# A change to a kernel

A Trainium2 kernel in raw Bass. Each change is traced through the code before it is run; then its result is given, and at the end why.

## The inputs

From the reference program:

~~~python
D_MODEL = 1024
BATCH = 1
SEQ = 256
DEPTH = 2
N_MIXERS = 2
N_A_LAYERS = (DEPTH + 1) // 2
N_B_LAYERS = DEPTH // 2
EPS = 1e-6
HG_HEADS = 6
HG_KDIM = 128
HG_VDIM = 128
HG_CHUNK = 64
HG_F = HG_HEADS * HG_KDIM
HG_V = HG_HEADS * HG_VDIM
MLA_HEADS = 6
MLA_Q_LORA = 384
MLA_KV_LORA = 256
MLA_NOPE = 128
MLA_ROPE = 64
MLA_QK = MLA_NOPE + MLA_ROPE
MLA_VDIM = 128
ROPE_THETA = 10000.0
Q_BLOCK = 128
MEM_LEN = 256
MEM_HEADS = 4
MEM_HDIM = 64
MEM_W = MEM_HEADS * MEM_HDIM
MIX_W = 768
OUT_W = MIX_W + MEM_W
HG_IN_W = 2 * HG_F + 2 * HG_V + MEM_W
MLA_IN_W = MLA_Q_LORA + MLA_KV_LORA + MLA_ROPE + MEM_W
D_FF = 2816
CONV_W = 3
DEPTH_2 = 1
CHUNK = 64
D_PLE = 256
D_CONV = 512
CONV_WIDTH = 31
N_HEADS_GLA = 4
D_GLA_K = 256
D_GLA_V = 512
HEAD_K = D_GLA_K // N_HEADS_GLA
HEAD_V = D_GLA_V // N_HEADS_GLA
GATE_RANK = 16
GATE_TAU = 16.0
D_MIX = D_CONV + D_GLA_V
D_IN = 2 * D_CONV + 2 * D_GLA_K + 2 * D_GLA_V + GATE_RANK
_drawn_inputs = setup_inputs
def setup_inputs(seed=0):
    out = dict(first_inputs(seed))
    for name, value in second_inputs(seed + 1).items():
        if name != "x":
            out[name + "_2"] = value
    return out
def setup_inputs(seed=0):
    import zlib
    import numpy as np
    out = dict(_drawn_inputs(seed))
    spreads = {}
    factors = {'mix_norm_g': 3.113,
     'mem_norm_g': 8.0,
     'mem_q_norm_g': 8.0,
     'mem_k_norm_g': 8.0,
     'conv_b': 2.706,
     'hg_out_norm_g': 4.366,
     'mla_qa_norm_g': 8.0,
     'mla_kva_norm_g': 8.0,
     'mla_q_norm_g': 8.0,
     'mla_k_norm_g': 8.0,
     'ffn1_norm_2': 3.646,
     'conv_b_2': 17.719,
     'conv_ln_g_2': 128.215,
     'conv_ln_b_2': 200.0,
     'gate_b_2': 5.132,
     'gla_norm_2': 31.392,
     'ffn2_norm_2': 27.147,
     'ple_norm_2': 200.0,
     'ffn_norm_g': 3.608,
     'mix_norm_2': 3.178,
     'gate_w_up_2': 2.836,
     'p_2': 4.297,
     'ple_w_gate_2': 6.14,
     'ple_w_proj_2': 4.305}
    for name, (base, spread) in spreads.items():
        noise = np.random.default_rng([zlib.crc32(name.encode()), seed]).standard_normal(out[name].shape)
        drawn = base * np.exp(spread * noise) if base else spread * noise
        out[name] = __import__('jax').numpy.asarray(drawn.astype(out[name].dtype))
    for name, factor in factors.items():
        out[name] = (out[name] * factor).astype(out[name].dtype)
    return out
~~~

## The kernel

This version passes the check below. Parts that the changes do not touch are left out, as marked.

~~~python
from contextlib import ExitStack
import numpy as np
import concourse.bass as bass
from concourse import mybir
F32 = mybir.dt.float32
F32R = mybir.dt.float32r
BF16 = mybir.dt.bfloat16
I32 = mybir.dt.int32
U8 = mybir.dt.uint8
ALU = mybir.AluOpType
ACT = mybir.ActivationFunctionType
AX = mybir.AxisListType.X
P = 128
S = 256
T = S // P
D = 1024
KT = D // P
# ... lines 18 to 24 left out
FFN_UNITS = CH + 1
HEADS = 6
HW = HEADS * P
MEM_HEADS, MEM_HD, MEM_W = 4, 64, 256
ROPE, HALF, QK = 64, 32, 192
G_HEADS, G_K = 4, 64
TAPS = 31
# ... lines 32 to 48 left out
U_IN2 = U_FFN2 + FFN_UNITS
U_OUT2 = U_IN2 + 7
# ... lines 51 to 67 left out
MASKS = LEVELS - 1
MU, MX = MASKS * 64, MASKS * 64 + P
NM = MX + P
# ... lines 71 to 80 left out
class Count:
    def __init__(self, sem):
        self.sem, self.n, self.turn, self.per = sem, 0, None, 0
    def inc(self, ins):
        ins.then_inc(self.sem, 1)
        self.n += 1
        return self.n
    def at(self, n):
        return n if self.turn is None else self.turn * self.per + n
# ... lines 90 to 94 left out
def build(nc, stream, vectors, masks, x_in, mem_in, pos_in, ple_in, fin_in, out):
    with ExitStack() as ctx:
# ... lines 97 to 99 left out
        def sem(name):
            if name not in sems:
                sems[name] = ctx.enter_context(nc.semaphore(name))
            return sems[name]
# ... lines 104 to 107 left out
        h_hi = sb("h_hi", [P, KT, S], F32R)
        h_lo = sb("h_lo", [P, KT, S], F32R)
        y_hi = sb("y_hi", [P, KT, S], F32R)
        y_lo = sb("y_lo", [P, KT, S], F32R)
# ... lines 112 to 114 left out
        msk = sb("msk", [P, NM], U8)
        zero = sb("zero", [P, P], BF16)
        trig = sb("trig", [P, 2, T, HALF])
        small = sb("small", [P, 192])
        mk_sq = sb("mk_sq", [P, T, MEM_W])[:, :, :]
        arena = sb("arena", [P, 9984])
        ps = ctx.enter_context(nc.psum_tensor("ps", [P, 8, 512], F32))
        def V(name, i=0, n=1):
            a, w = _cols[name]
            return vec[:, a + i:a + i + n]
# ... lines 125 to 129 left out
        def A(at, *shape):
            return room(arena, at, shape)
# ... lines 132 to 134 left out
        ident, causal, tri, ones = V("ident", 0, P), V("causal", 0, P), V("tri", 0, P), V("ones", 0, P)
# ... lines 136 to 140 left out
        msk_f = A(8192, NM)
        hq, hk = A(0, HEADS, S), A(1536, HEADS, S)
        hD, hR = A(3072, HEADS, S), A(4608, HEADS, S)
        hE = A(6144, HEADS, S)
        hA = A(7680, HEADS * T, P)
        hO = A(9216, HEADS, P)
        hv, qm0 = room(xflat, 0, (T, HW)), room(xflat, 1536, (T, MEM_W))
        ho, hsq, hg = A(3072, T, HW), A(4608, T, HW), A(0, T, HW)
        ma_sq, ma_qT, ma_p, ma_pT = A(4608, T, MEM_W), A(5120, 2, S), A(5632, 8, S), A(7680, 8, S)
        cq, ckv, qm1 = A(0, T, 384), A(768, T, 320), A(1408, T, MEM_W)
        q, kv, krh = A(1920, T, 1152), A(4224, T, 1536), A(7296, T, 384)
        rt = [A(8064 + 384 * i, T, 192) for i in range(4)]
        kr = A(9600, T, ROPE)
        qkT = (A(0, 4, S), A(8064, 4, S))
        mp = (A(9088, 3, P), A(9472, 3, P))
        mpT = (room(kflat, 0, (3, P)), room(vflat, 0, (3, P)))
# ... lines 157 to 166 stand in the diff
        cum = room(vflat, 512, (2, S))
        go, gosq = A(0, T, 512), A(1024, T, 512)
        g_abs = A(8056, T, 256)
        cv, sa, gg = A(0, 3, 512), A(1536, 3, S), A(2304, 3, S)
        fin, proj, sg = A(4096, D), A(5120, T, D), A(0, T, D)
        rings = [sem(f"raw_loaded{i}") for i in range(SLOTS)]
        s_hi, s_lo, s_used = sem("hi_ready"), sem("lo_ready"), sem("unit_used")
        s_evac, s_chain = sem("unit_evacuated"), sem("dve_chain")
        FFNS = ((U_FFN0, "cw0"), (U_FFN1, "cw1"), (U_FFN2, None), (U_FFN3, None))
# ... lines 176 to 181 stand in the diff
        def right(v, m):
            return v.rearrange("p h (b z m) -> p (h b) z m", z=2, m=m)[:, :, 1, :]
        def left(v, m):
            return v.rearrange("p h (b z m) -> p (h b) z m", z=2, m=m)[:, :, 0, :]
# ... lines 186 to 211 left out
            sp.wait_ge(sem("out_stored"), 16 * 2 * T)
        @block.gpsimd
        def _(pool):
            pool.memset(zero[:, :], 0.0).then_inc(sem("zero_set"), 1)
# ... lines 216 to 224 stand in the diff
            def pieces(u, end):
                return u * 3 + -(-end // PIECE)
            def three(o, lh, ll, rh, rl, start, stop):
                pe.matmul(o, lh, rh, start=start, stop=False, skip_group_check=True)
                pe.matmul(o, lh, rl, start=False, stop=False, skip_group_check=True)
                return pe.matmul(o, ll, rh, start=False, stop=stop, skip_group_check=True)
            def full(o, l, r, start=True, stop=True):
                return pe.matmul(o, l, r, start=start, stop=stop, skip_group_check=True)
            def rows(u, c0, n, banks, ah, al, kts=KT, width=NC3, col=0, norm=None):
                s = u % SLOTS
                for k in range(kts):
                    r = slice(k * width + c0, k * width + c0 + n)
                    pe.wait_ge(s_lo, pieces(u, r.stop))
                    if norm is not None:
                        pe.wait_ge(sem("hT_ready"), 4 * norm + k // 2 + 1)
                    for t in range(T):
                        tt = slice(t * P, (t + 1) * P)
                        m = three(ps[:, banks[t], col:col + n], ah[:, k, tt], al[:, k, tt],
                                  w_hi[:, s, r], w_lo[:, s, r], k == 0, k == kts - 1)
                return m
            def cols(u, j, o, norm=None):
                s = u % SLOTS
                for k in range(KT):
                    r = slice(k * NC3 + j * P, k * NC3 + j * P + P)
                    pe.wait_ge(s_lo, pieces(u, r.stop))
                    if norm is not None:
                        pe.wait_ge(sem("hT_ready"), 4 * norm + k // 2 + 1)
                    m = three(o, w_hi[:, s, r], w_lo[:, s, r], h_hi[:, k, :], h_lo[:, k, :], k == 0, k == KT - 1)
                return m
# ... lines 254 to 264 left out
            def kt_major(u, ah, al, ready):
                for k in range(KT):
                    s, e = (u + k // 3) % SLOTS, (k % 3) * D
                    pe.wait_ge(s_lo, pieces(u + k // 3, e + D))
                    ready(k)
                    for t in range(T):
                        tt = slice(t * P, (t + 1) * P)
                        for half in range(2):
                            r = slice(e + half * 512, e + half * 512 + 512)
                            m = three(ps[:, 2 * t + half, :], ah[:, k, tt], al[:, k, tt],
                                      w_hi[:, s, r], w_lo[:, s, r], k == 0, k == KT - 1)
                            if k == KT - 1 and 2 * t + half < 3:
                                m.then_inc(sem("sum_ready"), 1)
                    if k % 3 == 2 or k == KT - 1:
                        m.then_inc(s_used, 1)
            def ffn(i):
# ... lines 281 to 294 left out
                def down(r, j):
# ... lines 296 to 306 left out
                    m.then_inc(s_used, 1)
# ... lines 308 to 311 left out
                m.then_inc(s_used, 1)
# ... lines 313 to 334 left out
            def mem_attention(l):
# ... lines 336 to 362 left out
                for h in range(MEM_HEADS):
                    par, pair = h % 2, h // 2
# ... lines 365 to 414 left out
            for l in range(LEVELS):
# ... lines 416 to 434 left out
                m.then_inc(s_used, 1)
# ... lines 436 to 444 left out
            pe.wait_ge(s_evac, EV[U_G + 1])
            mem_keys(1)
            pe.wait_ge(sem("ho_done"), T)
            for h in range(HEADS):
# ... lines 449 to 451 left out
                if h % 2:
                    m.then_inc(sem("yT_ready"), 1)
            pe.wait_ge(sem("mkT_done"), 2)
            mem_attention(0)
            def y_wait(i):
                return lambda k: pe.wait_ge(sem("y_ready"), KT * i + k + 1)
            kt_major(U_OUT0, y_hi, y_lo, y_wait(0))
# ... lines 459 to 461 left out
            rows(U_MLA, 0, 384, (0, 1), h_hi, h_lo, norm=2).then_inc(s_used, 1)
            rows(U_MLA + 1, 0, 320, (2, 3), h_hi, h_lo).then_inc(s_used, 1)
            rows(U_MLA + 2, 0, MEM_W, (4, 5), h_hi, h_lo).then_inc(s_used, 1)
# ... lines 465 to 473 left out
            pe.wait_ge(s_evac, EV[U_MLA + 2])
            rows(U_UQ, 0, 384, (1, 2), y_hi, y_lo, 3, 768).then_inc(sem("uq_ready"), 1)
            rows(U_UQ, 384, 384, (3, 4), y_hi, y_lo, 3, 768).then_inc(s_used, 1)
            rows(U_UQ + 1, 0, 384, (5, 6), y_hi, y_lo, 3, 384).then_inc(s_used, 1)
            for j, b in enumerate(((7, 0), (1, 2), (3, 4))):
                if j:
                    pe.wait_ge(s_evac, EV[U_UQ])
                m = rows(U_UKV, 512 * j, 512, b, y_hi[:, 3:5, :], y_lo[:, 3:5, :], 2, 1536)
                m.then_inc(sem("ukv_ready") if j < 2 else s_used, 1)
            pe.wait_ge(sem("q_done"), 1)
            pe.wait_ge(sem("k_done"), 1)
            pe.wait_ge(s_evac, EV[U_UKV])
# ... lines 486 to 511 left out
            def head_O(h):
                pe.wait_ge(sem("mla_pT_done"), h + 1)
                if h >= 2:
                    pe.wait_ge(sem("y_ready"), KT + h - 1)
                o, vs = ps[:, 6 + h % 2, 0:S], slice(h * 256 + P, h * 256 + 256)
                pT = mpT[h % 2]
                full(o, kv[:, 0, vs], pT[:, 0:2, :].rearrange("p a b -> p (a b)"), True, False)
                full(ps[:, 6 + h % 2, P:S], kv[:, 1, vs], pT[:, 2, :], False, True).then_inc(sem("mla_o_ready"), 1)
# ... lines 520 to 528 left out
            pe.wait_ge(sem("y_ready"), KT + HEADS)
            mem_attention(1)
            kt_major(U_OUT1, y_hi, y_lo, y_wait(1))
            norm(3)
            ffn(1)
# ... lines 534 to 569 stand in the diff
                for par in range(2):
                    r = slice(par * 64, par * 64 + 64)
                    for f in range(2):
                        for t in range(T):
                            tt = slice(t * P, (t + 1) * P)
                            m = full(ps[:, bank + par, (2 * f + t) * P:(2 * f + t + 1) * P],
# ... lines 576 to 582 stand in the diff
                r = slice(par * 64, par * 64 + 64)
# ... lines 584 to 589 stand in the diff
                    par, f = h % 2, h // 2
                    o, hs = ps[:, 6 + t, h * P:(h + 1) * P], slice(h * P, (h + 1) * P)
                    if t:
# ... lines 593 to 606 stand in the diff
            pe.wait_ge(sem("x_done"), 4 * 7)
            s = U_PROJ % SLOTS
            for k in range(2):
                pe.wait_ge(s_lo, pieces(U_PROJ, (k + 1) * D))
                for t in range(T):
                    tt = slice(t * P, (t + 1) * P)
                    for half in range(2):
                        r = slice(k * D + half * 512, k * D + half * 512 + 512)
                        m = three(ps[:, 2 * t + half, :], y_hi[:, 3 + k, tt], y_lo[:, 3 + k, tt],
                                  w_hi[:, s, r], w_lo[:, s, r], k == 0, k == 1)
            m.then_inc(s_used, 1)
            norm(7)
            pe.wait_ge(s_evac, EV[U_PROJ])
            kt_major(U_GATE, h_hi, h_lo, lambda k: pe.wait_ge(sem("hT_ready"), 4 * 7 + k // 2 + 1))
        @block.scalar
        def _(act):
            evac = Count(s_evac)
            def copy(o, i, scale=1.0):
                return act.activation(o, i, ACT.Copy, scale=scale)
            def hi(r, u, p):
# ... lines 627 to 629 left out
                if p == 0:
                    act.wait_ge(rings[s], 16 * (u // SLOTS + 1) if r is None else r * 16 + 16 * (u // SLOTS + 1))
                    if u >= SLOTS:
                        act.wait_ge(s_used, u - 2 if r is None else r * 3 + (u - 2))
                a = extent(u, p) if r is None else slice(p * PIECE, (p + 1) * PIECE)
                copy(w_hi[:, s, a], raw[:, s, a]).then_inc(s_hi, 1)
            def split(u):
                for p in range(3):
                    hi(None, u, p)
            def unit(u, *moves):
                split(u + 2)
                act.wait_ge(s_used, u + 1)
                for move in moves[:-1]:
                    move()
                evac.inc(moves[-1]())
            def norm_a(i, between=None):
                for b in range(4):
                    t, r = b // 2, slice((b % 2) * 512, (b % 2) * 512 + 512)
                    if i:
                        act.wait_ge(sem("x_done"), 4 * (i - 1) + b + 1)
# ... lines 650 to 655 left out
            def norm_b(i, gain):
                for k in range(KT):
                    act.wait_ge(sem("xT_ready"), 4 * i + k // 2 + 1)
                    copy(h_hi[:, k, :], ps[:, 4 + k // 2, (k % 2) * S:(k % 2) * S + S], V(gain, k)).then_inc(sem("h_hi_done"), 1)
            def ffn(i):
                (U0, cw), n0 = FFNS[i], i * CH
                def at(r, n, per=3):
                    return n if r is None else r * per + n
                def body(r, j):
                    b, g = 4 + j % 3, j % 3
                    act.wait_ge(sem("up_ready"), at(r, n0 + j + 1))
                    if cw:
# ... lines 668 to 676 left out
                        act.wait_ge(sem("up_used"), at(r, UP0[i] + j + 1))
                        act.activation(sa[:, g, :], cv[:, g, 0:S], ACT.Silu).then_inc(sem("silu_done"), 1)
                    else:
                        act.activation(sa[:, g, :], ps[:, b, 0:S], ACT.Silu).then_inc(sem("silu_done"), 1)
# ... lines 681 to 684 left out
                    act.wait_ge(sem("gate_done"), at(r, n0 + j + 1))
                    copy(y_hi[:, g, :], gg[:, g, :]).then_inc(sem("g_hi_done"), 1)
# ... lines 687 to 696 left out
            def mem_kT(l):
                act.wait_ge(sem("mkT_ready"), l + 1)
                copy(mem_k[:, l, :, :].rearrange("p a b -> p (a b)"), ps[:, 4, :], V("mk", l)).then_inc(sem("mkT_done"), 1)
            def mem_attention(l):
                act.wait_ge(sem("ma_qT_ready"), l + 1)
                copy(ma_qT[:, :, :].rearrange("p a b -> p (a b)"), ps[:, 3, :], V("mq", l)).then_inc(sem("ma_qT_done"), 1)
                for g in range(4):
                    act.wait_ge(sem("ma_mx_done"), 4 * l + g + 1)
                    for pair in range(2):
                        n = 2 * g + pair
                        m = act.activation(ma_p[:, n, :], ps[:, 4 + g, pair * S:(pair + 1) * S], ACT.Exp,
                                           bias=small[:, 96 + n:97 + n], scale=MEM_HD ** -0.5,
# ... lines 709 to 769 left out
            def tok(dst, b, n, a=0, col=0):
                return [lambda t=t: copy(dst[:, t, a:a + n], ps[:, b + t, col:col + n]) for t in range(T)]
# ... lines 772 to 787 left out
            for n in range(2):
                u = U_G + n
                act.wait_ge(s_used, u + 1)
# ... lines 791 to 794 left out
            for t in range(T):
                copy(ho[:, t, 0:512], ps[:, 2 * t, :])
                copy(ho[:, t, 512:HW], ps[:, 2 * t + 1, 0:256]).then_inc(sem("ho_copied"), 1)
            mem_kT(1)
            for h in range(HEADS):
                act.wait_ge(sem("yT_ready"), h // 2 + 1)
                copy(y_hi[:, h, :], ps[:, h // 2, (h % 2) * S:(h % 2) * S + S], V("hgn")).then_inc(sem("y_hi_done"), 1)
# ... lines 802 to 813 left out
            for i in range(5):
# ... lines 815 to 817 left out
                copy(y_hi[:, i, :], ps[:, b, (i % 2) * S:(i % 2) * S + S], g).then_inc(sem("cT_hi_done"), 1)
# ... lines 819 to 822 left out
            act.wait_ge(s_used, U_UQ + 1)
# ... lines 824 to 830 left out
            copy(kv[:, 1, 0:512], ps[:, 0, :]).then_inc(sem("kv_copied"), 1)
# ... lines 832 to 835 left out
            act.wait_ge(s_used, U_UKV + 1)
# ... lines 837 to 856 left out
            def head_O(h):
                act.wait_ge(sem("mla_o_ready"), h + 1)
                copy(y_hi[:, h, :], ps[:, 6 + h % 2, 0:S]).then_inc(sem("y_hi_done"), 1)
# ... lines 860 to 875 left out
            ffn(2)
            norm_a(5, U_IN2)
            norm_b(5, "mix2")
# ... lines 879 to 923 stand in the diff
            act.wait_ge(sem("pleT_ready"), 1)
            copy(y_hi[:, 3:5, :].rearrange("p a b -> p (a b)"), ps[:, 7, :]).then_inc(sem("ple_hi_done"), 1)
            norm_a(7, U_PROJ)
            split(U_PROJ + 1)
            unit(U_PROJ, *[lambda b=b: copy(proj[:, b // 2, (b % 2) * 512:(b % 2) * 512 + 512], ps[:, b, :])
# ... lines 929 to 932 left out
            for b in range(4):
                if b < 3:
                    act.wait_ge(sem("sum_ready"), 3 * 7 + b + 1)
                else:
                    act.wait_ge(s_used, UNITS)
                act.activation(sg[:, b // 2, (b % 2) * 512:(b % 2) * 512 + 512], ps[:, b, :], ACT.Sigmoid).then_inc(sem("sg_done"), 1)
            act.wait_ge(sem("x_done"), 4 * 7 + 1)
            act.activation(junk[:, 0, :], x[:, 0, :], ACT.Square, accum_out=small[:, 0:1]).then_inc(sem("ss_done"), 1)
        @block.vector
        def _(dve):
            chain = Count(s_chain)
            def link(ins):
                chain.inc(ins)
                dve.wait_ge(s_chain, chain.at(chain.n))
            def lo(r, u, p):
# ... lines 948 to 953 left out
                dve.tensor_tensor(w_lo[:, s, a], raw[:, s, a], w_hi[:, s, a], ALU.subtract).then_inc(s_lo, 1)
            def split(u):
                for p in range(3):
                    lo(None, u, p)
            def rsqrt(out_, mean, n, t1, t2, scale=1.0):
                if mean is not None:
                    link(dve.tensor_scalar(t1, mean, scale, EPS, ALU.mult, ALU.add))
                link(dve.tensor_scalar(t2.bitcast(I32), t1.bitcast(I32), 1, None, ALU.logical_shift_right))
                link(dve.tensor_scalar(out_.bitcast(I32), t2.bitcast(I32), -1.0, float(0x5F3759DF), ALU.mult, ALU.add))
                g = 0.375
                link(dve.tensor_tensor(t2, out_, out_, ALU.mult))
                link(dve.scalar_tensor_tensor(t2, t2, -0.5 * g, t1, ALU.mult, ALU.mult))
                link(dve.scalar_tensor_tensor(out_, t2, 1.5 * g, out_, ALU.add, ALU.mult))
                link(dve.tensor_tensor(t2, out_, out_, ALU.mult))
                link(dve.scalar_tensor_tensor(t2, t2, g ** -2, t1, ALU.mult, ALU.mult))
                link(dve.scalar_tensor_tensor(t2, t2, 10.0 / 3, t2, ALU.subtract, ALU.mult))
                link(dve.scalar_tensor_tensor(out_, t2, 5.0, out_, ALU.add, ALU.mult))
# ... lines 971 to 991 left out
            def residual(i, u, scale=1.0, after=None):
                for b in range(4):
# ... lines 994 to 996 left out
                    else:
                        dve.wait_ge(s_used, u + 1)
                    dve.scalar_tensor_tensor(x[:, t, r], ps[:, b, :], scale, x[:, t, r],
                                             ALU.mult, ALU.add).then_inc(sem("x_done"), 1)
                if after:
                    lo(None, after, 1)
            def ffn(i):
                (U0, cw), n0 = FFNS[i], i * CH
                def at(r, n, per=3):
                    return n if r is None else r * per + n
                def body(r, j):
                    b, g = 4 + j % 3, j % 3
                    if cw:
                        dve.wait_ge(sem("ev_done"), at(r, UP0[i] + j + 1))
                        marks = []
                        for tap in (1, 0):
                            for z in range(2):
# ... lines 1014 to 1017 left out
                                if tap == 0:
                                    dve.wait_ge(s_chain, chain.at(marks[z]))
# ... lines 1020 to 1026 left out
                        dve.wait_ge(sem("up_used"), at(r, UP0[i] + j + 1))
                        dve.wait_ge(sem("silu_done"), at(r, n0 + j + 1))
# ... lines 1029 to 1090 left out
                                          ALU.subtract).then_inc(sem("y_ready"), 1)
# ... lines 1092 to 1218 left out
                dve.wait_ge(sem("y_hi_done"), n)
# ... lines 1220 to 1224 left out
                m.then_inc(sem("y_ready"), 1)
# ... lines 1226 to 1278 left out
            dve.wait_ge(s_evac, EV[U_UQ + 1])
            sq = [rt[i][:, 0, :] for i in range(4)]
            for t in range(T):
                for h in range(HEADS):
                    i = t * HEADS + h
                    if i >= 4:
                        dve.wait_ge(s_chain, chain.at(chain.n - 3))
                    chain.inc(squares(sq[i % 4], q[:, t, h * QK:(h + 1) * QK], small[:, i:i + 1], 1.0 / QK))
            dve.wait_ge(s_chain, chain.at(chain.n))
# ... lines 1288 to 1307 left out
            dve.wait_ge(s_evac, EV[U_UKV])
            for t in range(T):
                for h in range(HEADS):
                    i = t * HEADS + h
                    if i >= 4:
                        dve.wait_ge(s_chain, chain.at(chain.n - 3))
                    chain.inc(squares(sq[i % 4][:, 0:P], kv[:, t, h * 256:h * 256 + P], small[:, i:i + 1], 1.0 / QK))
            dve.wait_ge(s_chain, chain.at(chain.n))
# ... lines 1316 to 1329 left out
            scale = QK ** -0.5
            def head_S(h):
# ... lines 1332 to 1335 left out
                bank = ps[:, h % 2, :].rearrange("p (a b) -> p a b", b=P)
# ... lines 1337 to 1375 left out
            ffn(2)
            norm_a(5, U_IN2)
            norm_b(5, "mix2")
# ... lines 1379 to 1465 stand in the diff
            head_sums(gosq, 8, P)
            rsqrt(*stat(8), scale=1.0 / P)
            for t in range(T):
                for h in range(G_HEADS):
                    v = go[:, t, h * P:(h + 1) * P]
                    i = 72 + t * G_HEADS + h
                    m = dve.scalar_tensor_tensor(v, v, small[:, i:i + 1], gr[:, t, h * P:(h + 1) * P],
                                                 ALU.mult, ALU.mult)
# ... lines 1474 to 1482 stand in the diff
            ffn(3)
            dve.wait_ge(sem("ple_hi_done"), 1)
            for i in range(2):
                m = dve.tensor_tensor(y_lo[:, 3 + i, :], ps[:, 7, i * S:(i + 1) * S], y_hi[:, 3 + i, :], ALU.subtract)
# ... lines 1487 to 1493 left out
            dve.wait_ge(s_evac, EV[U_PROJ])
            for t in range(T):
                dve.wait_ge(sem("sg_done"), 2 * t + 2)
                link(dve.tensor_tensor(proj[:, t, :], proj[:, t, :], sg[:, t, :], ALU.mult))
                dve.tensor_tensor(x[:, t, :], x[:, t, :], proj[:, t, :], ALU.add).then_inc(sem("x_done"), 1)
            dve.wait_ge(sem("x_done"), 4 * 7 + 2)
# ... lines 1500 to 1508 left out
def lay_out(i):
    def grid(w, cols=None):
# ... lines 1511 to 1514 left out
    def unit(*parts):
        flat = [p.reshape(P, -1) for p in parts]
        n = sum(p.shape[1] for p in flat)
        return np.concatenate(flat + [np.zeros((P, UNIT - n), np.float32)], axis=1)
    def model(w, a, b, w2=None, a2=0, b2=0):
        parts = [w[:, a:b]] + ([w2[:, a2:b2]] if w2 is not None else [])
        return unit(grid(np.concatenate(parts, axis=1), NC3))
    def kt_major(w):
        g = grid(w)
        return [unit(g[:, 3 * j:3 * j + 3]) for j in range(-(-g.shape[1] // 3))]
# ... lines 1525 to 1534 left out
    mk, hg, mla, w2 = i["w_mem_kv"], i["hg_w_in"][0], i["mla_w_in"][0], i["w_in_2"][0]
    uq, ukv = i["mla_w_uq"][0], i["mla_w_ukv"][0]
    u = [model(mk[0], 0, 384), model(mk[0], 384, 512)]
    for a in (768, 0, 1536):
        u += [model(hg, a, a + 384), model(hg, a + 384, a + 768)]
    u += [model(mk[1], 0, 384), model(mk[1], 384, 512, hg, 3072, 3328)]
    u += [model(hg, 2304, 2688), model(hg, 2688, 3072)]
    u += kt_major(i["w_out"][0]) + ffn(i["w_up"][0], i["w_down"][0])
    u += [model(mla, 0, 384), model(mla, 384, 704), model(mla, 704, 960)]
    u += [unit(grid(uq[:, 0:768])), unit(grid(uq[:, 768:1152])), unit(grid(ukv))]
    u += kt_major(i["w_out"][1]) + ffn(i["w_up"][1], i["w_down"][1])
    u += ffn(i["ffn1_w_in_2"][0], i["ffn1_w_out_2"][0])
    tile = {"a": 0, "b": 512, "q": 1024, "k": 1280}
    order = ["a0", "b0", "a1", "b1", "a2", "b2", "a3", "b3", "q0", "q1", "k0", "k1"]
# ... lines 1549 to 1555 stand in the diff
    stream = np.stack(u)
    def col(g):
        return g.reshape(-1, P).T
    def every(v):
        return np.broadcast_to(v.reshape(1, -1), (P, v.size))
    def conv(layer):
        w, b = i["conv_w"][layer], i["conv_b"][layer]
        g = np.concatenate([w, b[None]], axis=0).reshape(4, 2, CH, P)
        return g.transpose(3, 2, 1, 0).reshape(P, CH * 8)
# ... lines 1565 to 1597 left out
    tok = lambda a: a.reshape(T, P, -1).transpose(1, 0, 2)
# ... lines 1599 to 1603 left out
def kernel(**inputs):
# ... lines 1605 to 1609 left out
    for name, a in lay_out(inputs).items():
        a = np.ascontiguousarray(a)
        arrays[f"in_{name}"] = a
        args.append(nc.dram_tensor(f"in_{name}", a.shape, mybir.dt.from_np(a.dtype), kind="ExternalInput").ap())
    args.append(nc.dram_tensor("out", (S, D), F32, kind="ExternalOutput").ap())
# ... lines 1615 to 1617 left out
~~~

## The check

Each version is built for the chip and then run in the instruction-level simulator with its race detector on. The run must end, and the outputs must be finite and agree with the reference within bounds. A version can fail by a data race, a semaphore race, a deadlock, NaN or inf, wrong values, a read of memory that it has not written, or a refusal by the build. The simulator fills memory that was never written with NaN and refuses most reads of bytes that still belong to an earlier tile.

## Change 1, to the kernel above

~~~diff
--- before.py
+++ after.py
@@ -157,10 +157,13 @@
         ga, gs, glu, cy = A(0, 4, S), A(1024, 4, S), A(2048, 4, S + TAPS - 1), A(3192, 4, S)
         gq, gk, glr = A(4216, 2, S), A(4728, 2, S), A(5240, S)
         gv, gr, la = A(5496, T, 512), A(6520, T, 512), A(7544, T, 256)
-        lnr = [A(4216 + 3840 + 256 * i, S) for i in range(4)]
+        lnr = [A(a, S) for a in (5240, 8568, 8824, 9600)]
+        tapr = [A(9088 + 256 * i, S) for i in range(2)]
         ple = A(9088, T, 256)
-        ep, en, ec = A(0, 2, S), A(512, 2, S), A(1024, 2, S)
-        qd, kd, qu, ku, ke = [A(1536 + 512 * i, 2, S) for i in range(5)]
+        ep, en, ec, qd = [A(512 * i, 2, S) for i in range(4)]
+        kd, ke = A(7544, 2, S), mk_sq
+        qu, ku = gq, gk
+        csq = A(2048, 4, S)
         q7, k7 = A(8056, 2, P), A(8312, 2, P)
         gA = [room(kflat, 512 * i, (4, P)) for i in range(2)]
         gO = [room(vflat, 256 * i, (2, P)) for i in range(2)]
@@ -176,6 +179,7 @@
         UP0 = (0, CH, None, None)
         FFN_NORM = (1, 3, 4, 6)
         HG_UNITS = [U_I, U_I + 1, U_MEM1, U_MEM1 + 1, U_G, U_G + 1]
+        IN2_TILES = (U_IN2, U_IN2 + 1, U_IN2 + 3, U_IN2 + 4)
         PLAIN = [0, 1, 2, 3, 4, 5] + HG_UNITS + [U_MLA, U_MLA + 1, U_MLA + 2, U_UQ, U_UQ + 1, U_UKV] + \
                 list(range(U_IN2, U_IN2 + 7)) + [U_PROJ]
         EV = {u: i + 1 for i, u in enumerate(PLAIN)}
@@ -216,9 +220,21 @@
             pool.wait_ge(sem("hg_o_ready"), 1)
             pool.wait_ge(sem("ma_qT_ready"), 1)
             pool.dma_start(x[:, :, :], x_in).then_inc(sem("x_back"), 16)
-            pool.wait_ge(sem("x_done"), 4 * 3)
+            for n, i in enumerate((2, 3)):
+                pool.wait_ge(sem("glu_ready"), n + 1)
+                for tap in range(TAPS - 1, -1, -1):
+                    w, g_ = V("dw", i * TAPS + tap), glu[:, i, tap:tap + S]
+                    if tap == TAPS - 1:
+                        m = pool.tensor_scalar(cy[:, i, :], g_, w, V("db", i), ALU.mult, ALU.add)
+                    else:
+                        pr = tapr[tap % 2]
+                        pool.tensor_scalar(pr, g_, w, None, ALU.mult).then_inc(sem("pool_tap"), 1)
+                        pool.wait_ge(sem("pool_tap"), (TAPS - 1) * n + TAPS - 1 - tap)
+                        pool.wait_ge(sem("pool_chain"), TAPS * n + TAPS - 1 - tap)
+                        m = pool.tensor_tensor(cy[:, i, :], pr, cy[:, i, :], ALU.add)
+                    m.then_inc(sem("pool_chain"), 1)
+            pool.wait_ge(sem("x_done"), 4 * 6)
             pool.dma_start(ple, ple_in).then_inc(sem("ple_loaded"), 16)
-            pool.wait_ge(sem("x_done"), 4 * 6)
             pool.dma_start(fin, fin_in).then_inc(sem("fin_loaded"), 16)
         @block.tensor
         def _(pe):
@@ -534,36 +550,29 @@
             norm(4)
             ffn(2)
             norm(5)
-            for n in range(4):
-                u = U_IN2 + n
+            for n, u in enumerate(IN2_TILES):
                 if n >= 2:
-                    pe.wait_ge(s_evac, EV[u - 2])
+                    pe.wait_ge(s_evac, EV[IN2_TILES[n - 2]])
                 for j in range(3):
                     m = cols(u, j, ps[:, (n % 2) * 2 + j // 2, (j % 2) * S:(j % 2) * S + S], 5)
                 m.then_inc(s_used, 1)
-            rows(U_IN2 + 4, 0, 256, (4, 5), h_hi, h_lo)
-            cols(U_IN2 + 4, 2, ps[:, 6, 0:S]).then_inc(s_used, 1)
-            pe.wait_ge(s_evac, EV[U_IN2 + 2])
-            rows(U_IN2 + 5, 0, 384, (0, 1), h_hi, h_lo).then_inc(s_used, 1)
-            pe.wait_ge(s_evac, EV[U_IN2 + 3])
-            rows(U_IN2 + 6, 0, 384, (2, 3), h_hi, h_lo).then_inc(s_used, 1)
-            pe.wait_ge(s_evac, EV[U_IN2 + 4])
-            for t in range(T):
-                m = full(ps[:, 7, t * 256:(t + 1) * 256], glr[:, t * P:(t + 1) * P], V("gup", 0, 256))
-            m.then_inc(sem("gate_ready"), 1)
+                if n == 1:
+                    rows(U_IN2 + 2, 0, 256, (4, 5), h_hi, h_lo)
+                    cols(U_IN2 + 2, 2, ps[:, 6, 0:S]).then_inc(s_used, 1)
+                if n == 2:
+                    pe.wait_ge(s_evac, EV[U_IN2 + 2])
+                    for t in range(T):
+                        m = full(ps[:, 7, t * 256:(t + 1) * 256], glr[:, t * P:(t + 1) * P], V("gup", 0, 256))
+                    m.then_inc(sem("gate_ready"), 1)
             pe.wait_ge(sem("la_done"), 1)
             for f in range(2):
                 for t in range(T):
                     m = full(ps[:, 6, f * S + t * P:f * S + (t + 1) * P], la[:, t, f * P:(f + 1) * P], tri)
             m.then_inc(sem("cum_ready"), 1)
-            pe.wait_ge(sem("cy_done"), 1)
-            for i in range(4):
-                m = full(ps[:, 4, 0:S], ones, cy[:, i, :], i == 0, i == 3)
-            m.then_inc(sem("mean_ready"), 1)
-            pe.wait_ge(sem("ysq_done"), 1)
-            for i in range(4):
-                m = full(ps[:, 5, 0:S], ones, ga[:, i, :], i == 0, i == 3)
-            m.then_inc(sem("var_ready"), 1)
+            pe.wait_ge(s_evac, EV[IN2_TILES[2]])
+            rows(U_IN2 + 5, 0, 384, (0, 1), h_hi, h_lo).then_inc(s_used, 1)
+            pe.wait_ge(s_evac, EV[IN2_TILES[3]])
+            rows(U_IN2 + 6, 0, 384, (2, 3), h_hi, h_lo).then_inc(s_used, 1)
             pe.wait_ge(s_evac, EV[U_IN2 + 6])
             pe.wait_ge(sem("gla_in_done"), 1)
             def pair_scores(bank, lhs, rhs):
@@ -576,7 +585,6 @@
                                      lhs[r, f, tt], rhs[r, f, tt])
                 return m
             pair_scores(0, kd, qd).then_inc(sem("g_s_ready"), 1)
-            pe.wait_ge(sem("var_used"), 1)
             pair_scores(6, ku, qu).then_inc(sem("g_s_ready"), 1)
             pair_scores(4, ke, qd).then_inc(sem("g_s_ready"), 1)
             for par in range(2):
@@ -584,6 +592,15 @@
                 for f in range(2):
                     m = full(ps[:, 2 + par, f * P:(f + 1) * P], k7[r, f, :], q7[r, f, :])
             m.then_inc(sem("g_s_ready"), 1)
+            pe.wait_ge(sem("cy_done"), 1)
+            pe.wait_ge(sem("pool_chain"), 2 * TAPS)
+            for i in range(4):
+                m = full(ps[:, 2, S:2 * S], ones, cy[:, i, :], i == 0, i == 3)
+            m.then_inc(sem("mean_ready"), 1)
+            pe.wait_ge(sem("ysq_done"), 1)
+            for i in range(4):
+                m = full(ps[:, 3, S:2 * S], ones, csq[:, i, :], i == 0, i == 3)
+            m.then_inc(sem("var_ready"), 1)
             pe.wait_ge(sem("gA_done"), 1)
             for t in range(T):
                 for h in range(G_HEADS):
@@ -593,14 +610,17 @@
                         full(o, gO[par][:, f, :], gv[:, 0, hs], True, False)
                     m = full(o, gA[par][:, 2 * f + t, :], gv[:, t, hs], t == 0, True)
             m.then_inc(sem("g_o_ready"), 1)
-            pe.wait_ge(sem("go_done"), T)
-            for h in range(G_HEADS):
-                for t in range(T):
-                    m = pe.transpose(ps[:, 4 + h // 2, (h % 2) * S + t * P:(h % 2) * S + (t + 1) * P],
-                                     go[:, t, h * P:(h + 1) * P], ident)
-                if h % 2:
-                    m.then_inc(sem("yT_ready"), 1)
-            kt_major(U_OUT2, y_hi, y_lo, y_wait(2))
+            def gla_y(k):
+                if k == 4:
+                    pe.wait_ge(sem("go_done"), T)
+                    for h in range(G_HEADS):
+                        for t in range(T):
+                            m = pe.transpose(ps[:, 4 + h // 2, (h % 2) * S + t * P:(h % 2) * S + (t + 1) * P],
+                                             go[:, t, h * P:(h + 1) * P], ident)
+                        if h % 2:
+                            m.then_inc(sem("yT_ready"), 1)
+                pe.wait_ge(sem("y_ready"), KT * 2 + k + 1)
+            kt_major(U_OUT2, y_hi, y_lo, gla_y)
             norm(6)
             ffn(3)
             pe.wait_ge(sem("pleT_done"), 1)
@@ -879,45 +899,50 @@
             split(U_IN2 + 1)
             spots = [(ga, 0), (gs, 0), (ga, 1), (gs, 1), (ga, 2), (gs, 2), (ga, 3), (gs, 3),
                      (gq, 0), (gq, 1), (gk, 0), (gk, 1)]
-            for n in range(4):
+            def spots_of(n):
                 def spot(j):
                     dst, i = spots[3 * n + j]
                     return act.activation(dst[:, i, :], ps[:, (n % 2) * 2 + j // 2, (j % 2) * S:(j % 2) * S + S],
                                           ACT.Sigmoid if dst is gs else ACT.Copy)
-                unit(U_IN2 + n, *[lambda j=j: spot(j) for j in range(3)])
-            unit(U_IN2 + 4,
+                return [lambda j=j: spot(j) for j in range(3)]
+            unit(U_IN2, *spots_of(0))
+            unit(U_IN2 + 1, *spots_of(1))
+            unit(U_IN2 + 2,
                  *[lambda t=t: act.activation(gr[:, t, 256:512], ps[:, 4 + t, 0:256], ACT.Silu) for t in range(T)],
                  lambda: copy(glr, ps[:, 6, 0:S]))
-            unit(U_IN2 + 5, *tok(gv, 0, 384))
-            unit(U_IN2 + 6, *tok(gv, 2, P, 384),
-                 *[lambda t=t: act.activation(gr[:, t, 0:256], ps[:, 2 + t, P:384], ACT.Silu) for t in range(T)])
+            unit(U_IN2 + 3, *spots_of(2))
             act.wait_ge(sem("gl_done"), 1)
             act.activation(g_abs, la, ACT.Abs).then_inc(sem("ga1"), 1)
             act.wait_ge(sem("ga1"), 1)
             act.activation(g_abs, g_abs, ACT.Exp, scale=-1.0).then_inc(sem("ga2"), 1)
             act.wait_ge(sem("ga2"), 1)
             act.activation(g_abs, g_abs, ACT.Ln, bias=1.0).then_inc(sem("g_ln_done"), 1)
+            unit(U_IN2 + 4, *spots_of(3))
             act.wait_ge(sem("cum_ready"), 1)
             copy(cum[:, :, :].rearrange("p a b -> p (a b)"), ps[:, 6, :]).then_inc(sem("cum_copied"), 1)
-            for i in range(4):
-                act.wait_ge(sem("yn_done"), 1)
-                act.activation(ga[:, i, :], cy[:, i, :], ACT.Silu, scale=V("lng", i), bias=V("lnb", i)).then_inc(sem("cs_done"), 1)
-            for i in range(4):
-                act.wait_ge(sem("cs_done"), i + 1)
-                copy(y_hi[:, i, :], ga[:, i, :]).then_inc(sem("y_hi_done"), 1)
-            act.wait_ge(sem("conv_done"), 1)
+            act.wait_ge(sem("cum_copied"), 1)
             act.activation(ep, cum, ACT.Exp, scale=1.0 / 16)
             act.activation(en, cum, ACT.Exp, scale=-1.0 / 16).then_inc(sem("gexp_done"), 1)
             act.wait_ge(sem("ec_in_done"), 1)
             act.activation(ec, ec, ACT.Exp, scale=1.0 / 16).then_inc(sem("gexp_done"), 1)
+            unit(U_IN2 + 5, *tok(gv, 0, 384))
+            unit(U_IN2 + 6, *tok(gv, 2, P, 384),
+                 *[lambda t=t: act.activation(gr[:, t, 0:256], ps[:, 2 + t, P:384], ACT.Silu) for t in range(T)])
+            act.wait_ge(sem("yn_done"), 1)
+            for i in range(4):
+                act.activation(csq[:, i, :], cy[:, i, :], ACT.Silu, scale=V("lng", i), bias=V("lnb", i)).then_inc(sem("cs_done"), 1)
+            for i in range(4):
+                act.wait_ge(sem("cs_done"), i + 1)
+                copy(y_hi[:, i, :], csq[:, i, :]).then_inc(sem("y_hi_done"), 1)
+            split(U_OUT2 + 2)
             act.wait_ge(sem("g_o_ready"), 1)
             for t in range(T):
                 copy(go[:, t, :], ps[:, 6 + t, :]).then_inc(sem("go_copied"), 1)
             for h in range(G_HEADS):
                 act.wait_ge(sem("yT_ready"), 3 + h // 2 + 1)
                 copy(y_hi[:, 4 + h, :], ps[:, 4 + h // 2, (h % 2) * S:(h % 2) * S + S], V("glan", h)).then_inc(sem("y_hi_done"), 1)
-            for u in range(U_OUT2, U_OUT2 + 3):
-                split(u + 2)
+            split(U_OUT2 + 3)
+            split(U_OUT2 + 4)
             norm_a(6)
             norm_b(6, "ffn3")
             ffn(3)
@@ -1379,87 +1404,95 @@
             split(U_IN2 + 1)
             link(dve.memset(glu[:, :, 0:TAPS - 1], 0.0))
             pad = TAPS - 1
-            for n in range(4):
-                split(U_IN2 + n + 2)
-                dve.wait_ge(s_evac, EV[U_IN2 + n])
-                for i in ((0,), (1,), (2, 3), ())[n]:
-                    m = dve.tensor_tensor(glu[:, i, pad:pad + S], ga[:, i, :], gs[:, i, :], ALU.mult)
-                if n == 2:
-                    link(m)
-            split(U_IN2 + 6)
-            split(U_IN2 + 7)
-            split(U_IN2 + 8)
+            taps = [(i, tap) for tap in range(TAPS - 1, -1, -1) for i in range(2)]
+            marks = []
+            def conv(n):
+                for i, tap in taps[len(marks):len(marks) + n]:
+                    w, g_ = V("dw", i * TAPS + tap), glu[:, i, tap:tap + S]
+                    if tap == TAPS - 1:
+                        m = dve.tensor_scalar(cy[:, i, :], g_, w, V("db", i), ALU.mult, ALU.add)
+                    else:
+                        dve.wait_ge(s_chain, chain.at(marks[-2]))
+                        m = dve.scalar_tensor_tensor(cy[:, i, :], g_, w, cy[:, i, :], ALU.mult, ALU.add)
+                    marks.append(chain.inc(m))
+            def gated(i):
+                return dve.tensor_tensor(glu[:, i, pad:pad + S], ga[:, i, :], gs[:, i, :], ALU.mult)
+            split(U_IN2 + 2)
+            dve.wait_ge(s_evac, EV[U_IN2])
+            gated(0)
+            split(U_IN2 + 3)
+            dve.wait_ge(s_evac, EV[U_IN2 + 1])
+            gated(2).then_inc(sem("glu_ready"), 1)
+            link(gated(1))
+            conv(4)
+            split(U_IN2 + 4)
+            conv(12)
+            split(U_IN2 + 5)
+            conv(4)
+            dve.wait_ge(s_evac, EV[U_IN2 + 3])
+            gated(3).then_inc(sem("glu_ready"), 1)
             dve.wait_ge(sem("gate_ready"), 1)
             dve.tensor_tensor(la, ps[:, 7, :].rearrange("p (a b) -> p a b", b=256),
                                   V("gb", 0, 256).unsqueeze(1).to_broadcast([P, T, 256]), ALU.add).then_inc(sem("gl_done"), 1)
+            conv(8)
             dve.wait_ge(sem("g_ln_done"), 1)
             dve.scalar_tensor_tensor(la, la, 0.0, g_abs, ALU.min, ALU.subtract).then_inc(sem("la_done"), 1)
-            marks = []
-            for tap in range(TAPS - 1, -1, -1):
-                for i in range(4):
-                    w = V("dw", i * TAPS + tap)
-                    g_ = glu[:, i, tap:tap + S]
-                    if tap == TAPS - 1:
-                        m = dve.tensor_scalar(cy[:, i, :], g_, w, V("db", i), ALU.mult, ALU.add)
-                    else:
-                        dve.wait_ge(s_chain, chain.at(marks[-4]))
-                        m = dve.scalar_tensor_tensor(cy[:, i, :], g_, w, cy[:, i, :], ALU.mult, ALU.add)
-                    marks.append(chain.inc(m))
-            dve.wait_ge(s_chain, chain.at(chain.n))
-            dve.tensor_copy(small[:, 140:141], small[:, 72:73]).then_inc(sem("cy_done"), 1)
-            dve.wait_ge(sem("mean_ready"), 1)
-            mean = ps[:, 4, 0:S].unsqueeze(1).to_broadcast([P, 4, S])
-            link(dve.tensor_tensor(cy, cy, mean, ALU.subtract))
-            dve.tensor_tensor(ga, cy, cy, ALU.mult).then_inc(sem("ysq_done"), 1)
-            dve.wait_ge(sem("var_ready"), 1)
-            dve.tensor_copy(lnr[3], ps[:, 5, 0:S]).then_inc(sem("var_used"), 1)
-            dve.wait_ge(sem("var_used"), 1)
-            rsqrt(lnr[2], lnr[3], S, lnr[0], lnr[1])
-            dve.tensor_tensor(cy, cy, lnr[2].unsqueeze(1).to_broadcast([P, 4, S]), ALU.mult).then_inc(sem("yn_done"), 1)
-            for i in range(4):
-                dve.wait_ge(sem("y_hi_done"), 12 + i + 1)
-                m = dve.tensor_tensor(y_lo[:, i, :], ga[:, i, :], y_hi[:, i, :], ALU.subtract)
-                m.then_inc(sem("y_ready"), 1)
-            dve.wait_ge(sem("y_ready"), 2 * KT + 4)
-            dve.tensor_copy(small[:, 140:141], small[:, 72:73]).then_inc(sem("conv_done"), 1)
+            split(U_IN2 + 6)
+            conv(8)
             dve.wait_ge(sem("cum_copied"), 1)
             c8, e8 = [v.rearrange("p f (c s) -> p (f c) s", s=CHUNK) for v in (cum, ec)]
             dve.tensor_tensor(e8, c8[:, :, CHUNK - 1:CHUNK].to_broadcast([P, 8, CHUNK]), c8, ALU.subtract).then_inc(sem("ec_in_done"), 1)
+            split(U_IN2 + 7)
             dve.wait_ge(sem("gexp_done"), 1)
             gsc = G_K ** -0.5
             link(dve.scalar_tensor_tensor(qd, gq, gsc, ep, ALU.mult, ALU.mult))
             dve.scalar_tensor_tensor(qu, gq, gsc, en, ALU.mult, ALU.mult)
             dve.tensor_tensor(kd, gk, en, ALU.mult)
-            dve.tensor_tensor(ku, gk, ep, ALU.mult)
             dve.wait_ge(sem("gexp_done"), 2)
             link(dve.tensor_tensor(ke, gk, ec, ALU.mult))
+            dve.tensor_tensor(ku, gk, ep, ALU.mult)
             for f in range(2):
                 dve.tensor_scalar(k7[:, f, 0:CHUNK], ke[:, f, 0:CHUNK], ep[:, f, 127:128], None, ALU.mult)
                 dve.tensor_copy(k7[:, f, CHUNK:P], ke[:, f, CHUNK:P])
                 dve.tensor_copy(q7[:, f, 0:CHUNK], qd[:, f, P:P + CHUNK])
                 m = dve.tensor_scalar(q7[:, f, CHUNK:P], qd[:, f, P + CHUNK:S], ep[:, f, 191:192], None, ALU.mult)
             m.then_inc(sem("gla_in_done"), 1)
+            conv(12)
+            split(U_IN2 + 8)
+            conv(2 * TAPS)
+            dve.wait_ge(s_chain, chain.at(chain.n))
+            dve.tensor_copy(small[:, 140:141], small[:, 72:73]).then_inc(sem("cy_done"), 1)
             def three_d(b, n=4):
                 return ps[:, b, 0:n * P].rearrange("p (a b) -> p a b", b=P)
+            dve.wait_ge(sem("mean_ready"), 1)
+            mean = ps[:, 2, S:2 * S].unsqueeze(1).to_broadcast([P, 4, S])
+            link(dve.tensor_tensor(cy, cy, mean, ALU.subtract))
+            dve.tensor_tensor(csq, cy, cy, ALU.mult).then_inc(sem("ysq_done"), 1)
             dve.wait_ge(sem("g_s_ready"), 1)
             for par in range(2):
                 chain.inc(dve.tensor_copy(gA[par], three_d(par)))
-            dve.wait_ge(s_chain, chain.at(chain.n))
-            dve.wait_ge(sem("g_s_ready"), 2)
-            for par in range(2):
-                chain.inc(dve.copy_predicated(gA[par], msk[:, MU:MU + P].unsqueeze(1).to_broadcast([P, 4, P]),
-                                              three_d(6 + par)))
-            dve.wait_ge(s_chain, chain.at(chain.n))
-            dve.wait_ge(sem("g_s_ready"), 3)
-            for par in range(2):
-                chain.inc(dve.copy_predicated(gA[par], msk[:, MX:MX + P].unsqueeze(1).to_broadcast([P, 4, P]),
-                                              three_d(4 + par)))
+            dve.wait_ge(sem("var_ready"), 1)
+            dve.tensor_copy(lnr[3], ps[:, 3, S:2 * S]).then_inc(sem("var_used"), 1)
+            dve.wait_ge(sem("var_used"), 1)
+            rsqrt(lnr[2], lnr[3], S, lnr[0], lnr[1])
+            dve.tensor_tensor(cy, cy, lnr[2].unsqueeze(1).to_broadcast([P, 4, S]), ALU.mult).then_inc(sem("yn_done"), 1)
+            for n, (mask, bank) in enumerate(((MU, 6), (MX, 4))):
+                dve.wait_ge(s_chain, chain.at(chain.n))
+                dve.wait_ge(sem("g_s_ready"), n + 2)
+                for par in range(2):
+                    chain.inc(dve.copy_predicated(gA[par], msk[:, mask:mask + P].unsqueeze(1).to_broadcast([P, 4, P]),
+                                                  three_d(bank + par)))
             dve.wait_ge(s_chain, chain.at(chain.n))
             dve.wait_ge(sem("g_s_ready"), 4)
             for par in range(2):
                 dve.memset(gA[par][CHUNK:P, :, 0:CHUNK], 0.0)
                 m = dve.tensor_copy(gO[par], three_d(2 + par, 2))
             m.then_inc(sem("gA_done"), 1)
+            for i in range(4):
+                dve.wait_ge(sem("y_hi_done"), 12 + i + 1)
+                m = dve.tensor_tensor(y_lo[:, i, :], csq[:, i, :], y_hi[:, i, :], ALU.subtract)
+                m.then_inc(sem("y_ready"), 1)
+            split(U_OUT2 + 2)
             for t in range(T):
                 dve.wait_ge(sem("go_copied"), t + 1)
                 link(dve.tensor_tensor(gosq[:, t, :], go[:, t, :], go[:, t, :], ALU.mult))
@@ -1474,9 +1507,8 @@
                 m.then_inc(sem("go_done"), 1)
             for h in range(G_HEADS):
                 y_lo_from(4 + h, 4 + h // 2, (h % 2) * S, V("glan", h), 16 + 2 * (h // 2) + 2)
-            for u in range(U_OUT2 + 0, U_OUT2 + 3):
-                if u + 2 > U_IN2 + 8:
-                    split(u + 2)
+            split(U_OUT2 + 3)
+            split(U_OUT2 + 4)
             residual(5, U_OUT2 + 2)
             norm_a(6)
             norm_b(6, "ffn3")
@@ -1549,7 +1581,9 @@
     starts = [tile[n[0]] + P * int(n[1]) for n in order]
     for n in range(4):
         u.append(unit(grid(np.concatenate([w2[:, a:a + P] for a in starts[3 * n:3 * n + 3]], axis=1))))
-    u += [model(w2, 2304, 2560, w2, 2560, 2576), model(w2, 1536, 1920), model(w2, 1920, 2048, w2, 2048, 2304)]
+        if n == 1:
+            u.append(model(w2, 2304, 2560, w2, 2560, 2576))
+    u += [model(w2, 1536, 1920), model(w2, 1920, 2048, w2, 2048, 2304)]
     u += kt_major(i["w_out_2"][0]) + ffn(i["ffn2_w_in_2"][0], i["ffn2_w_out_2"][0])
     u += kt_major(i["ple_w_proj_2"][0]) + kt_major(i["ple_w_gate_2"][0])
     assert len(u) == UNITS
~~~

### Trace

1. The diff in order.
- Arena: `lnr` at 5240, 8568, 8824, 9600; new `tapr` 9088..9600; `kd` on `la` (7544), `ke` on `mk_sq`, `qu`/`ku` on `gq`/`gk`, `csq` on `glu` (2048..3072), `qd` at 1536.
- `IN2_TILES` = U_IN2+0, 1, 3, 4.
- Pool: conv channels 2 and 3, with `glu_ready`, `pool_tap`, `pool_chain`; the `ple` DMA now waits for x_done 24.
- PE: the gate unit is +2; cum comes before +5 and +6; mean/var use banks 2 and 3, columns 256..511; `gla_y` puts the GLA transposes inside `kt_major`.
- ACT and DVE: reordered; DVE convolves channels 0 and 1 in slices through `conv(n)`.
- `lay_out`: the gate unit goes after the second tile.

2. Do weights and consumers agree? The list becomes tile0, tile1, 2304.., tile2, tile3, 1536.., 1920... PE uses U_IN2, +1, then rows/cols on +2, +3, +4, then +5 and +6. s_used and evac rise in the same order, so EV indices match. Spots: n=0 gives ga0, gs0, ga1; n=1 gives gs1, ga2, gs2; n=2 gives ga3, gs3, gq0; n=3 gives gq1, gk0, gk1. DVE runs `gated(0)` after EV[+0], `gated(2)` and `gated(1)` after EV[+1], `gated(3)` after EV[+3]. Each has both inputs.

3. PSUM in the projection. Tile 0 uses banks 0,1; tile 1 uses 2,3; +2 uses 4,5,6. Could rows on 4..6 hit norm 5's readers? Tile 0 waited `hT_ready` to 4*5+4, which covers the hi and lo reads. Tile 2 waits EV[+0]; tile 3 waits EV[+1]; +5 on 0,1 waits EV[+3]; +6 on 2,3 waits EV[+4]. Gate on bank 7 waits EV[+2], whose last move is the `glr` copy out of bank 6. Cum on bank 6 waits la_done, later still.

4. Is there a cycle among splits? ACT `split(u)` needs s_used >= u-2.
- ACT unit(+2) splits +4 (s_used +2, tile 1 done) and waits +3, given by rows/cols on +2. DVE split +2 precedes its wait on EV[+0], and split +3 precedes EV[+1].
- DVE split +4 sits after `conv(4)`; its hi is in unit(+2). DVE split +5 has its hi in unit(+3), which needs only s_used +3.
- EV[+3] needs tile 2, lo +3: done. gate_ready follows, then gl_done, g_ln_done, la_done.
- ACT unit(+4) splits +6 and waits for tile 3, lo +4: done. cum_ready needs la_done: done.
- DVE split +6, then ec_in_done; ACT meets that before unit(+5), which splits +7. DVE split +7 follows ec_in_done, so it is reachable.
- PE +5 and +6 need lo +5 and +6, both earlier. DVE split +8 has its hi in unit(+6), whose split needs only rows +5. No cycle.

5. DVE conv by hand. `taps` has 62 entries, i alternating 0,1. The calls take 4+12+4+8+8+12 = 48, and `conv(2 * TAPS)` takes the remaining 14. At the third entry marks[-2] is entry 0, the same channel; in the middle and at the last it is again the same channel. Other `link`s between slices only raise the count. The input is ordered by `link(gated(1))`, after `gated(0)` and the linked pad memset.

6. Pool loop. n=0, tap 30: first product, chain 1. Tap 29: tapr[1], pool_tap wait 30-29 = 1, pool_chain wait 1, add gives 2. Tap 28: waits 2 and 2. Tap 0: waits 30 and 30, add gives 31. n=1 tap 29: pool_tap 31, pool_chain 32, after tap 30 gave 32. The last add gives 62 = 2*TAPS. Is tapr[1] overwritten at tap 27 while tap 29's add reads it? Tap 28 waited for chain 2, which is that add. Across n, tapr[0] is rewritten at tap 28 after the wait for 32. All operands are SBUF fp32, and the Trainium skill's bar on GpSimd touching PSUM is not met. Pool reads pad columns and glu[2], ordered by glu_ready from a DVE instruction after the memset.

7. Aliases, one at a time.
- `ep`, `en` cover ga. ACT writes them after its wait on gl_done, later on DVE's FIFO than `gated(3)`. `ec`, `qd` cover gs; DVE, gs's reader, writes them after its `cum_copied` wait, which comes through `la_done` from after `gated(3)`.
- `kd` over `la`: the PE cum matmuls read la; DVE waits cum_copied first.
- `qu` in place on gq: qd, the other reader, is linked. `ku` in place on gk: kd reads gk before, ke reads and is linked, then ku writes. The moved `ku` line matters and is in the right place.
- `ke` on `mk_sq`: the shape (T, 256) equals (2, S); the last printed user is `mem_keys(1)`, layers earlier.
- q7, k7 over g_abs: DVE read g_abs before la_done.
- `lnr[0]` over glr: PE read it before gate_ready; it ends at 5496, where gv starts. `lnr[1]` starts at 8568, where k7 ends. `lnr[3]` ends at 9856, inside 9984.
- `csq` over glu: written after mean_ready, and PE had waited cy_done and pool_chain 62, so both engines' glu reads are over.

8. Do mean and variance in half a bank destroy the k7 scores? `full(..., start=True)` clears has_written bits over the bank, not the data, as the Trainium skill's PSUM page says, and each k7 score is one finished matmul. Scores in columns 0..255 survive until the gO copies. Collisions: DVE reads the mean from bank 2 before ysq_done, and PE then writes bank 3 while DVE reads at most banks 0 and 1. EV[+6] was waited before banks 2 and 3 were written.

9. The gA path. g_s_ready 1 copies banks 0,1; the loop waits 2 for banks 6,7 and 3 for 4,5, each after the chain wait; then 4 for gO. PE writes banks 6,7 outputs only after gA_done. mean_ready needs cy_done, which DVE gives before waiting on any score. Without `var_used`, bank 6,7 scores need cum's read finished; gla_in_done follows cum_copied.

10. The conv tail. yn_done, then ACT writes csq; PE's variance reads ended before var_ready. ACT raises y_hi_done 13..16; DVE raises y_ready to 17..20 after gA_done.

11. `gla_y` in `kt_major`. k=0 waits y_ready 17, so gA, gO and variance reads of banks 0..3 are past. k=0..3 use y tiles 0..3. At k=4 PE waits go_done, transposes into banks 4,5, then waits 21. Open sums in banks 0..3 are untouched. k=6 needs lo of U_OUT2+2, which DVE splits before go_copied; ACT splits it before g_o_ready, needing only s_used U_IN2+7. ACT and DVE splits of +3 and +4 need units through U_OUT2+1, used by k=5; every y tile is finished before those splits. go over ep/en and gosq over ec/qd come after g_o_ready.

12. `ple` on tapr's bytes: x_done 24 is the end of residual 5, well after pool_chain 62. The transposing lines for ple are left out; PE's printed tail has them only inside norm or ffn, whose bodies are unseen. Any ple_loaded wait there, after norm 6, can be met, since 24 arrives from residual 5 alone.

13. Weighing: no fault was found. The riskiest new access is `csq` over `glu` while Pool may still convolve, closed by `pe.wait_ge(sem("pool_chain"), 2 * TAPS)` ahead of mean_ready. Remaining doubt lies in unseen lines and in the builder's view of Pool `tensor_scalar` with two pointer scalars. The forecast is that the version will pass.

Verdict before the run: it passes the check (chance of passing: 86 in 100).

### Result

The version passed the check.

## Why change 1 passed

A near version was refused by the build:

~~~text
ValueError: I-123: Engine Pool is invalid for TensorScalarPtr instruction. Must be DVE. A scalar_tensor_tensor runs only on the Vector engine (DVE), and the compiler refuses the program. Use nc.vector.scalar_tensor_tensor
  line 1646, in kernel: build(nc, *args)
  line 216, in build: @block.gpsimd
  line 232, in _: m = pool.scalar_tensor_tensor(cy[:, i, :], g_, w, cy[:, i, :], ALU.mult, ALU.add)
~~~

From that version to this one:

~~~diff
--- before.py
+++ after.py
@@ -158,8 +158,9 @@
         gq, gk, glr = A(4216, 2, S), A(4728, 2, S), A(5240, S)
         gv, gr, la = A(5496, T, 512), A(6520, T, 512), A(7544, T, 256)
-        lnr = [y_lo[:, 4 + i, :].bitcast(F32) for i in range(4)]
+        lnr = [A(a, S) for a in (5240, 8568, 8824, 9600)]
+        tapr = [A(9088 + 256 * i, S) for i in range(2)]
         ple = A(9088, T, 256)
         ep, en, ec, qd = [A(512 * i, 2, S) for i in range(4)]
-        kd, ke = [y_hi[:, 4 + 2 * i:6 + 2 * i, :].bitcast(F32) for i in range(2)]
+        kd, ke = A(7544, 2, S), mk_sq
         qu, ku = gq, gk
         csq = A(2048, 4, S)
@@ -220,6 +221,4 @@
             pool.wait_ge(sem("ma_qT_ready"), 1)
             pool.dma_start(x[:, :, :], x_in).then_inc(sem("x_back"), 16)
-            pool.wait_ge(sem("x_done"), 4 * 3)
-            pool.dma_start(ple, ple_in).then_inc(sem("ple_loaded"), 16)
             for n, i in enumerate((2, 3)):
                 pool.wait_ge(sem("glu_ready"), n + 1)
@@ -229,8 +228,12 @@
                         m = pool.tensor_scalar(cy[:, i, :], g_, w, V("db", i), ALU.mult, ALU.add)
                     else:
+                        pr = tapr[tap % 2]
+                        pool.tensor_scalar(pr, g_, w, None, ALU.mult).then_inc(sem("pool_tap"), 1)
+                        pool.wait_ge(sem("pool_tap"), (TAPS - 1) * n + TAPS - 1 - tap)
                         pool.wait_ge(sem("pool_chain"), TAPS * n + TAPS - 1 - tap)
-                        m = pool.scalar_tensor_tensor(cy[:, i, :], g_, w, cy[:, i, :], ALU.mult, ALU.add)
+                        m = pool.tensor_tensor(cy[:, i, :], pr, cy[:, i, :], ALU.add)
                     m.then_inc(sem("pool_chain"), 1)
             pool.wait_ge(sem("x_done"), 4 * 6)
+            pool.dma_start(ple, ple_in).then_inc(sem("ple_loaded"), 16)
             pool.dma_start(fin, fin_in).then_inc(sem("fin_loaded"), 16)
         @block.tensor
~~~

The change moves two conv channels to Pool, so each tap after a channel's first needs a multiply and an add into `cy` there. The near version used one `pool.scalar_tensor_tensor` for that. The build refused it: "Engine Pool is invalid for TensorScalarPtr instruction. Must be DVE". That rule comes from the message.

Here each such tap is `pool.tensor_scalar(pr, g_, w, None, ALU.mult)` and then `pool.tensor_tensor(cy[:, i, :], pr, cy[:, i, :], ALU.add)`, which the build accepts.

The split adds a buffer. `wait_ge(sem("pool_tap"), ...)` holds each add for its product. `pool_chain` holds it for the previous add, so `tapr[1]`, filled at tap 29, is free before tap 27 refills it. The two `tapr` rows fill 9088 to 9600, exactly the bytes of `ple`. The near version started that DMA at x_done 12. This one starts it after the taps, at `pool.wait_ge(sem("x_done"), 4 * 6)`. The old DMA position together with `tapr` was not run.

PE's waits on `cy_done` and `pool_chain` 62 before `mean_ready` keep `csq` off `glu` until both convolutions end. A version without them was not run.

On a chip. No chip run of this version is shown, and a pass in the simulator leaves that open.

The trace in hindsight. Step 6 decided it. Its counts recompute: 1 and 1 at tap 29, 30 and 30 at tap 0, 31 and 32 at tap 29 of the second channel, 62 at the end. It checked memory and order but not why the tap is two instructions.

Step 7 is false in "the last printed user is `mem_keys(1)`". Only that call is printed; `mk_sq` itself is named only at its allocation and as `ke`. The closure rested on left-out lines.

Step 3 on norm 5's readers and step 12 on `ple_loaded` rested on left-out lines too.

Step 13's doubt about Pool `tensor_scalar` with two pointer scalars is settled: the build took it. The simulator found no fault in the `mk_sq` reuse or the late `ple` load.

To carry over. When elementwise work moves from DVE to Pool, check that the builder allows each instruction form on Pool. If a fused form is split in two, check the new scratch buffer's waits and every other tenant of its bytes, DMAs included.
